# A change to a kernel

A Trainium2 kernel in Tile. Each change is traced through the code before it is run; then its result is given, and at the end why.

## The inputs

From the reference program:

~~~python
D_MODEL = 2048
BATCH = 1
SEQ = 256
DEPTH = 2
N_MIXERS = 2
N_LAYERS_A = (DEPTH + N_MIXERS - 1) // N_MIXERS
N_LAYERS_B = DEPTH // N_MIXERS
CHUNK = 64
EPS = 1e-6
A_HEADS = 8
A_DV = D_MODEL // A_HEADS
A_DK = A_DV // 2
A_QK = A_HEADS * A_DK
A_V = A_HEADS * A_DV
A_IN = 2 * A_QK + 2 * A_V + 4 * A_HEADS
B_EXPAND = 128
B_HEADS = D_MODEL // B_EXPAND
B_DK = B_EXPAND
B_DV = D_MODEL // B_HEADS
B_F = B_HEADS * B_DK
B_V = B_HEADS * B_DV
B_IN = 3 * B_F + 2 * B_V
D_FF = 5504
CONV_W = 3
kernel_name = "hybrid_mlstm_hgrn2_convglu_encoder"
_drawn_inputs = setup_inputs
def setup_inputs(seed: int = 0) -> dict:
    key = jax.random.key(seed)
    ks = jax.random.split(key, 20)
    f32 = jnp.float32
    nrm = lambda k, shape, scale: jax.random.normal(k, shape, f32) * scale
    i_bias = -3.0 + 0.1 * jax.random.normal(ks[0], (N_LAYERS_A, 2, A_HEADS), f32)
    f_bias = jnp.linspace(3.0, 6.0, A_HEADS, dtype=f32) + 0.1 * jax.random.normal(ks[1], (N_LAYERS_A, 2, A_HEADS), f32)
    b_gate = jnp.stack([i_bias[:, 0], f_bias[:, 0], i_bias[:, 1], f_bias[:, 1]], axis=1).reshape(N_LAYERS_A, 4 * A_HEADS)
    return {
        "x": jax.random.normal(ks[2], (BATCH, SEQ, D_MODEL), f32),
        "norm_mix_g": 1.0 + nrm(ks[3], (DEPTH, D_MODEL), 0.02),
        "norm_ffn_g": 1.0 + nrm(ks[4], (DEPTH, D_MODEL), 0.02),
        "mlstm_w_in": nrm(ks[5], (N_LAYERS_A, D_MODEL, A_IN), D_MODEL ** -0.5),
        "mlstm_b_gate": b_gate,
        "mlstm_head_g": 1.0 + nrm(ks[6], (N_LAYERS_A, A_V), 0.02),
        "mlstm_w_out": nrm(ks[7], (N_LAYERS_A, A_V, D_MODEL), A_V ** -0.5),
        "hgrn_w_in": nrm(ks[8], (N_LAYERS_B, D_MODEL, B_IN), D_MODEL ** -0.5),
        "hgrn_lb": nrm(ks[9], (DEPTH, B_F), 0.5),
        "hgrn_head_g": 1.0 + nrm(ks[10], (N_LAYERS_B, B_V), 0.02),
        "hgrn_w_out": nrm(ks[11], (N_LAYERS_B, B_V, D_MODEL), B_V ** -0.5),
        "ffn_w_up": nrm(ks[12], (DEPTH, D_MODEL, 2 * D_FF), D_MODEL ** -0.5),
        "ffn_conv_w": nrm(ks[13], (DEPTH, CONV_W, D_FF), CONV_W ** -0.5),
        "ffn_conv_b": nrm(ks[14], (DEPTH, D_FF), 0.02),
        "ffn_w_down": nrm(ks[15], (DEPTH, D_FF, D_MODEL), D_FF ** -0.5),
        "final_g": 1.0 + nrm(ks[16], (D_MODEL,), 0.02),
    }
def setup_inputs(seed=0):
    import zlib
    import numpy as np
    out = dict(_drawn_inputs(seed))
    spreads = {}
    factors = {'mlstm_head_g': 3.77,
     'hgrn_head_g': 21.318,
     'ffn_conv_b': 3.556,
     'final_g': 8.444,
     'norm_ffn_g': 3.522}
    for name, (base, spread) in spreads.items():
        noise = np.random.default_rng([zlib.crc32(name.encode()), seed]).standard_normal(out[name].shape)
        drawn = base * np.exp(spread * noise) if base else spread * noise
        out[name] = __import__('jax').numpy.asarray(drawn.astype(out[name].dtype))
    for name, factor in factors.items():
        out[name] = (out[name] * factor).astype(out[name].dtype)
    return out
~~~

## The kernel

This version passes the check below. Parts that the changes do not touch are left out, as marked.

~~~python
from contextlib import ExitStack
import numpy as np
import concourse.bass as bass
import concourse.tile as tile
from concourse import mybir
F32 = mybir.dt.float32
F32R = mybir.dt.float32r
I32 = mybir.dt.int32
AF = mybir.ActivationFunctionType
ALU = mybir.AluOpType
PSUM = bass.MemoryType.PSUM
P = 128
T = 256
D = 2048
KT = D // P
FT = 5504 // P
FA = 22
FB = FT - FA
AH = 8
BH = 16
EPS = 1e-6
QSCALE = 128 ** -0.5
BIG = 1.0e4
NEG = -3.0e38
_COLS = [
    ("mix_g", 2 * KT), ("ffn_g", 2 * KT), ("a_head_g", KT), ("b_head_g", KT),
    ("lb", 2 * KT), ("b_gate", 1), ("conv_b", 2 * FT), ("conv_w", 2 * 3 * FT),
]
OFF, _n = {}, 0
for _name, _w in _COLS:
    OFF[_name] = _n
    _n += _w
NPP = _n
STEP = 1.9
SPREAD = 2.4
LOOK = 3
RAW = 3
WB = 4
MORE = 2
MIX = 5
# ... lines 41 to 49 stand in the diff
QUAD = 32
TMS = (0, 4, 8, 11, 15, 18, 21)
LEVELS = (1, 2, 4, 8, 16, 32, 64)
FINE = 5
C_ID, C_MF, C_MB, C_SUM, C_LV = 0, 128, 384, 640, 768
MASKS = C_LV - C_MF
NCST = C_LV + FINE * QUAD
def trunk_kernel(ctx, tc, xT, x_d, fg_d, pp_d, cst_d, w_gate, w_first, w_aq, w_ak, w_av, w_ao, w_aout, w_ao2,
                 w_bq, w_bv, w_bg, w_bout, w_bo2, w_up, w_d0, w_d1, w_d3, out, mscr, tscr):
    nc = tc.nc
    act, dve, pool, pe = nc.scalar, nc.vector, nc.gpsimd, nc.tensor
    keep = ctx.enter_context(tc.tile_pool(name="keep", bufs=1))
    wpool = ctx.enter_context(tc.tile_pool(name="wpool", bufs=1))
    ev = ctx.enter_context(tc.tile_pool(name="ev", bufs=1))
    psm = ctx.enter_context(tc.tile_pool(name="psm", bufs=4, space=PSUM))
    psa = ctx.enter_context(tc.tile_pool(name="psa", bufs=4, space=PSUM))
    pp = keep.tile([P, NPP], F32, name="pp")
    ident = keep.tile([P, P + 32], F32, name="ident")[:, 0:P]
    ones = keep.tile([P, P], F32, name="ones")
    pad = keep.tile([P, 8], F32, name="pad")
    hmx = keep.tile([P, 2], F32, name="mhalf")
    hm = keep.tile([P, 2, D], F32, name="hm")
    def col(name, i):
        o = OFF[name] + i
        return pp[:, o:o + 1]
    def aux(name):
        return psa.tile([P, 512], F32, tag="aux", name=name)
    class Side:
        def __init__(self):
            self.now, self.jobs = 0.0, []
        def push(self, gen):
            self.jobs.append([gen, self.now])
# ... lines 82 to 86 left out
        def tick(self, dt):
            self.now += dt
            for job in list(self.jobs):
                if job[1] <= self.now:
                    self.step(job)
        def until(self, ready):
            while not ready():
                assert self.jobs
                for job in list(self.jobs):
# ... lines 96 to 98 left out
    side, held = Side(), []
    class Chunk:
        def __init__(self, kind, src, nk, x, done, before=None, last=False, swap=(), first=False, paced=False, fixed=False):
            self.last, self.swap, self.first, self.paced, self.fixed = last, swap, first, paced, fixed
            self.kind, self.src, self.nk, self.x, self.done, self.before = kind, src, nk, x, done, before
            self.width = {"fm": 256, "tm": 512, "st": 512}[kind]
    pin = tc.keep_in_program_order
    turns = dict(w=0, t=0)
    def load_raw(src, b0, b1, start=nc.sync.dma_start):
        raw = wpool.tile([P, 2048], F32, tag="raw", bufs=RAW, name="raw")
        start(raw[:, :b1 - b0], src[:, b0:b1])
        return raw
    def split_weights(chunks):
        def parts(r, m, pin=lambda ins: ins, more=None):
# ... lines 113 to 117 left out
            wh, wl = (where.tile([P, 1024], F32R, tag=n, bufs=bufs, name=n) for n in ("wh", "wl"))
            pin(act.copy(wh[:, :m], r))
            pin(dve.tensor_tensor(wl[:, :m], r, wh[:, :m].bitcast(F32), ALU.subtract))
            return wh, wl
        first, loaded = chunks[0], []
        raws = first.load(loaded, chunks[1])
        for k in range(KT):
            for i in range(k, k + 2 if k else 1) if k % 2 == 0 else ():
                first.x(i, pin)
            wh, wl = parts(raws[k], 512, pin)
            if k == 1:
                first.x(1, pin)
            yield wh, wl, 1
        for ch in chunks[1:]:
# ... lines 132 to 135 left out
            for b0 in range(0, total, 2048):
                b1 = min(total, b0 + 2048)
                raw = loaded.pop(0) if loaded else load_raw(ch.src, b0, b1, late if ch.paced else nc.sync.dma_start)
                for c0 in range(0, b1 - b0, 1024):
                    m = min(1024, b1 - b0 - c0)
                    at = b0 + c0 if ch is chunks[1] else total
                    if at == 0:
                        first.gate()
                    if at < LOOK * 1024:
                        wh, wl = parts(raw[:, c0:c0 + m], m, pin)
                    elif ch is chunks[2] and b0 == c0 == 0:
                        wh, wl = parts(raw[:, c0:c0 + m], m, first.behind_v)
                    else:
                        wh, wl = parts(raw[:, c0:c0 + m], m)
# ... lines 150 to 155 left out
    def split_squares(ch, parts):
        units, raws, kept = (ch.nk + 1) // 2, {}, {}
        side.until(lambda: all(ch.waits))
        def raw(u):
            if u not in raws and u < units:
                n = 1536 if u in ch.stored else min(2048, 1024 * ch.nk - 2048 * u)
                raws[u] = load_raw(ch.src, 2048 * u, 2048 * u + n)
# ... lines 163 to 167 left out
        def combine(u):
            r, T = raw(u), temporary(ch.pool, "T")
            B11, B22, B21, B12 = (r[:, j * 512:(j + 1) * 512] for j in range(4))
            T2, T3, T4 = (T[:, j * 512:(j + 1) * 512] for j in range(3))
            for x, y, out in ((B12, B22, T3), (B12, B11, B12), (B22, B12, T2), (B21, T2, T4)):
                dve.tensor_tensor(out, x, y, ALU.subtract)
            kept[u] = T
        for u in range(units):
            r = raw(u)
            yield *parts(r[:, 0:1024], 1024, more=ch.pool), 1
            if u + 1 in ch.seven and u + 1 not in ch.stored:
                combine(u + 1)
            if u in ch.seven:
# ... lines 181 to 183 left out
            if u in ch.seven:
                yield *parts(kept[u][:, 1024:1536], 512, more=ch.pool), 1
    def banks():
        return [psm.tile([P, 512], F32, tag="mm", name="mm") for _ in range(2)]
    def squares_by_seven(ch, fetch, ready):
        P1, P6, P7, P5 = psm_ = banks() + banks()
        C11, C12, C21, C22 = psa_ = [aux("pc") for _ in range(4)]
        begun = set()
        held.append(ch)
        def product(ps, x, w, stop, pin=lambda ins: ins, bank=None):
            (xh, xl), (wh, wl) = x, w
            bank = bank or id(ps)
            for i, (a, b) in enumerate(((xh, wh), (xh, wl), (xl, wh))):
                pin(pe.matmul(ps, a, b, start=bank not in begun, stop=stop and i == 2))
# ... lines 198 to 202 left out
        def ending(u0):
            while len(ready) < ch.nk - 2 * u0:
                fetch()
            for t in range(2):
                c, todo, left = (C11, C12, C21, C22)[2 * t:2 * t + 2], [], iter(ready)
                for k in range(2 * u0, ch.nk, 2):
                    p, x0 = next(left)[:2], half(ch.x(k), t)
                    todo += [(0, x0, block(p, 0))]
                    if k + 1 == ch.nk:
                        todo += [(1, x0, block(p, 1))]
                        break
                    q, x1 = next(left)[:2], half(ch.x(k + 1), t)
                    todo += [(1, x1, block(p, 1)), (0, x1, block(q, 0)), (1, x0, block(q, 1))]
                if t:
                    todo.sort(key=lambda o: o[0])
                end = [max(i for i, o in enumerate(todo) if o[0] == j) for j in range(2)]
                tail = [o for o in todo if o[0]] if t else []
                for i, (j, x, w) in enumerate(todo[:len(todo) - len(tail)]):
                    product(c[j], x, w, i == end[j], pin)
                if t:
                    rest, n = psm.tile([P, 512], F32, tag="mm", name="rest"), len(tail) - 1
                    for i, (_, x, w) in enumerate(tail):
                        product(c[1][:, 0:256], x, [v[:, 0:256] for v in w], i == n, pin, id(c[1]))
                    for i, (_, x, w) in enumerate(tail):
                        product(rest[:, 0:256], x, [v[:, 256:512] for v in w], i == n, pin, id(rest))
                    c = (*c, rest)
                ch.half(c, t)
        units, last = (ch.nk + 1) // 2, max(ch.seven)
        alone = max(set(range(units)) - set(ch.seven))
        for u in range(units):
            if ch.last and u == units - END:
                ending(u)
                held.pop()
                return
            fetch()
            p = ready.pop(0)
            end = u == units - 1
            if 2 * u + 1 == ch.nk:
                x = ch.x(2 * u)
                for ps, t, w in ((C11, 0, 0), (C12, 0, 1), (C21, 1, 0), (C22, 1, 1)):
                    product(ps, half(x, t), block(p[:2], w), True)
                side.tick(2.7)
                break
            x0, x1 = ch.x(2 * u), ch.x(2 * u + 1)
            A11, A21, A12, A22 = half(x0, 0), half(x0, 1), half(x1, 0), half(x1, 1)
            def products(*them):
                for ps, x, w in them:
                    product(ps, x, w, u == last if ps in psm_ else end)
                    side.tick(0.65)
            def piece():
                fetch()
                q = ready.pop(0)[:2]
                return block(q, 0), block(q, 1)
            B11, B22 = block(p[:2], 0), block(p[:2], 1)
            if u in ch.seven:
                S1, S3, S2, S4 = ch.sums(u)
                products((P1, A11, B11))
                if not end:
                    products((C12, S4, B22))
# ... lines 262 to 281 stand in the diff
        held.pop()
        ch.done(psa_)
    def stream(chunks):
        pieces = split_weights(chunks)
        ready = []
        def fetch():
            p = next(pieces, None)
            if p is not None:
                ready.append(p)
        for _ in range(LOOK):
            fetch()
        for ch in chunks:
            if ch.before:
                ch.before()
            if ch.kind == "st":
                squares_by_seven(ch, fetch, ready)
                continue
            ps = banks()
            k = 0
            while k < ch.nk:
                fetch()
                wh, wl, n = ready.pop(0)
                if ch.kind == "fm":
                    ops = [(kk, f, part) for kk in range(n) for f in range(2) for part in "hl"]
                    for i in ch.swap:
                        i -= 2 * k
                        if 0 <= i < 2 * n - 1:
                            ops[2 * i + 1:2 * i + 3] = ops[2 * i + 2], ops[2 * i + 1]
                    hold = pin if ch.fixed else lambda ins: ins
                    for kk, f, part in ops:
                        x = ch.x(k + kk)
                        c = kk * ch.width + f * P
                        if part == "h":
                            hold(pe.matmul(ps[f], wh[:, c:c + P], x, start=k + kk == 0, stop=False))
                            continue
                        if f:
                            side.tick(0.65)
                        hold(pe.matmul(ps[f][:, 0:T], wl[:, c:c + P], x[:, 0:T], start=False, stop=k + kk == ch.nk - 1))
                    k += n
                    continue
                for kk in range(n):
                    x = ch.x(k)
                    st, sp = k == 0, k == ch.nk - 1
                    c = slice(kk * 512, (kk + 1) * 512)
                    ops = [(t, i) for t in range(2) for i in range(3)]
                    if ch.first and k in (0, 2):
                        ops.sort(key=lambda o: (0, 2, 1)[o[1]])
                    for t, i in ops:
                        a, w = ((0, wh), (0, wl), (T, wh))[i]
                        pe.matmul(ps[t], x[:, a + t * P:a + (t + 1) * P], w[:, c], start=st and i == 0, stop=sp and i == 2)
                    side.tick(1.3)
                    k += 1
            ch.done(ps)
    def split(dst, src, gcol, pin=lambda ins: ins):
        pin(act.activation(dst[:, 0:T], src, AF.Copy, scale=gcol))
        pin(dve.scalar_tensor_tensor(dst[:, T:2 * T], src, gcol, dst[:, 0:T].bitcast(F32), ALU.mult, ALU.subtract))
    def fm_sum(mp, ps, dst):
        b = mp.tile([P, T], F32, tag="b", bufs=3, name="b")
        act.copy(b, ps[:, T:2 * T])
        dve.tensor_tensor(dst, ps[:, 0:T], b, ALU.add)
    def fm_scaled(mp, ps, R, dst, scale=None):
        fm_sum(mp, ps, dst)
        if scale is None:
            dve.tensor_tensor(dst, dst, R, ALU.mult)
        else:
# ... lines 347 to 352 stand in the diff
            self.xs, self.rc_, self.R_ = [None] * KT, None, None
        def take(self, k, src, g=None, *pin):
            self.xs[k] = keep.tile([P, 2 * T], F32R, tag=f"xt{k}", name=f"xt{k}")
            split(self.xs[k], src, col(self.g, self.o + k) if g is None else g, *pin)
        def squares(self, c, pin=lambda ins: ins):
            if c == 0:
                self.ss = ev.tile([P, 2, 4], F32, tag="ss8", bufs=2, name="ss8")
            cs = slice(512 * c, 512 * c + 512)
            for t in range(2):
                square(hm[:, t, cs], self.ss[:, t, c:c + 1], pin)
        def total(self, pin=lambda ins: ins):
            ss = self.ss
            pin(dve.tensor_tensor(ss[:, :, 0:2], ss[:, :, 0:2], ss[:, :, 2:4], ALU.add))
            pin(dve.tensor_tensor(ss[:, :, 0:1], ss[:, :, 0:1], ss[:, :, 1:2], ALU.add))
        def add(self, c):
            self.squares(c)
            side.push(self.turn(c))
        def turn(self, c):
            yield 2.5
            while held and not held[-1].rest:
                yield 1.0
            for k0 in (4 * c, 4 * c + 2):
                pz = psm.tile([P, 512], F32, tag="mm", name="pz") if held else aux("pz")
                for k in (k0, k0 + 1):
                    for t in range(2):
                        o = (k - k0) * T + t * P
                        pe.transpose(pz[:, o:o + P], hm[:, t, k * P:(k + 1) * P], ident)
                for k in (k0, k0 + 1):
                    self.take(k, pz[:, (k - k0) * T:(k - k0 + 1) * T])
                yield 1.0
            if c == 3:
                self.total()
                self.finish()
                self.spread()
        def finish(self):
            sums = [self.ss[:, t, 0:1] for t in range(2)]
            rc = ev.tile([P, 2], F32, tag="rc", bufs=2, name="rc")
            for t in range(2):
                dve.tensor_scalar(rc[:, t:t + 1], sums[t], 1.0 / D, EPS, ALU.mult, ALU.add)
# ... lines 392 to 398 stand in the diff
            for t in range(2):
                pe.matmul(pr[:, t * P:(t + 1) * P], ones[:, 0:P], dg[:, t * P:(t + 1) * P], start=True, stop=True)
            self.R_ = ev.tile([P, T], F32, tag="R", bufs=1, name="R")
            act.copy(self.R_, pr[:, 0:T])
        @property
        def R(self):
            side.until(lambda: self.R_ is not None)
            return self.R_
        @property
        def rc(self):
            side.until(lambda: self.rc_ is not None)
            return self.rc_
        def x(self, k):
            side.until(lambda: self.xs[k] is not None)
            return self.xs[k]
    class FinalNorm:
        def begin(self, mp):
            small = mp.tile([P, 64], F32, name="fss")
            self.ss = small[:, 0:8].rearrange("p (a b) -> p a b", a=2)
            self.rc = small[:, 8:10]
        def load(self):
            self.g = [keep.tile([P, 512], F32, tag=f"xt{c}", name=f"fg{c}") for c in range(4)]
            for c in range(4):
                pool.dma_start(self.g[c], fg_d[:, c * 512:(c + 1) * 512].broadcast_to([P, 512]))
        def add(self, c):
            cs = slice(512 * c, 512 * c + 512)
            for t in range(2):
                square(hm[:, t, cs], self.ss[:, t, c:c + 1])
            side.push(self.scale(c))
        def scale(self, c):
# ... lines 429 to 465 left out
    def square(src, total, pin=lambda ins: ins):
        jk = ev.tile([P, 512], F32, tag="jk", bufs=1, name="jk")
        pin(act.activation(jk, src, AF.Square, accum_out=total))
    def head_scale(ss, width):
        rs = ev.tile([P, 2], F32, tag="rs", bufs=6, name="rs")
# ... lines 471 to 473 left out
    def project(wsrc, nk, x, norm):
        def done(c):
            def f_(ps):
# ... lines 477 to 479 left out
                if norm is not None:
                    norm.add(c)
            return f_
        return [Chunk("tm", wsrc(c), nk, x, done(c)) for c in range(4)]
    def slot(j, name, more=None):
        where = keep if j < KT else more
        return where.tile([P, 2 * T], F32R, tag=f"yt{j}", name=f"{name}{j}")
    def token_sums(mp, i, a, b, S, last=None):
        m = 384 if last else 512
        sx = mp.tile([P, 2 * m], F32R, tag=f"sx{i}", name="sx")
        for i, (x, y, op) in enumerate(((a[:, P:T], b[:, P:T], ALU.add), (a[:, P:T], a[:, 0:P], ALU.subtract),
                                        (S[:, 0:P], a[:, 0:P], ALU.subtract), (b[:, 0:P], S[:, 2 * P:3 * P], ALU.subtract))):
            dve.tensor_tensor(S[:, i * P:(i + 1) * P], x, y, op)
        act.copy(sx[:, 0:m], S[:, 0:m])
        dve.tensor_tensor(sx[:, m:2 * m], S[:, 0:m], sx[:, 0:m].bitcast(F32), ALU.subtract)
        if last:
            act.copy(last[0], S[:, m:512])
            dve.tensor_tensor(last[1], S[:, m:512], last[0].bitcast(F32), ALU.subtract)
        return [(sx[:, i * P:(i + 1) * P], sx[:, m + i * P:m + (i + 1) * P]) for i in range(m // P)] + ([last] if last else [])
    def pair(src, nk, c0, x, sums, norm, seven):
        def part(t, c):
            o = 512 * (c0 + c)
            return hm[:, t, o:o + 512]
        def mid(ps):
            P1, P6, P7, P5 = ps
            u = ev.tile([P, 512], F32, tag="jk", bufs=1, name="u")
            act.copy(u, P1)
            dve.tensor_tensor(part(0, 0), part(0, 0), P1, ALU.add)
            dve.tensor_tensor(u, u, P6, ALU.add)
            dve.tensor_tensor(part(0, 1), part(0, 1), P5, ALU.add)
            dve.tensor_tensor(part(0, 1), part(0, 1), u, ALU.add)
            dve.tensor_tensor(part(1, 1), part(1, 1), P5, ALU.add)
            dve.tensor_tensor(u, u, P7, ALU.add)
            pool.tensor_tensor(part(1, 0), part(1, 0), u, ALU.add)
            pool.tensor_tensor(part(1, 1), part(1, 1), u, ALU.add)
        def done(ps):
            for c in range(2):
                for t in range(2):
                    h = part(t, c)
                    dve.tensor_tensor(h, h, ps[2 * t + c], ALU.add)
                if norm is not None and c == 0:
                    norm.add(c0)
            if norm is not None:
                side.push(second())
        def second():
            yield 3.0
            norm.add(c0 + 1)
        ch = Chunk("st", src, nk, x, done)
        ch.mid, ch.seven, ch.sums = mid, seven, sums
        ch.stored, ch.waits, ch.pool, ch.ends, ch.rest = {}, (), None, False, False
        return ch
    def prepare(tiles, todo, first, period, finished, start, ahead):
        loaded = []
        def load(i):
            if i < len(todo):
                r = tiles(i)
                for j in range(2):
# ... lines 537 to 542 stand in the diff
            load(1)
        for i, (_, dst) in enumerate(todo):
# ... lines 545 to 551 stand in the diff
            if ahead:
                load(i + 2)
            yield period / 3
            if not ahead:
                load(i + 1)
        finished.append(True)
    early = ([], []), ([], [])
    def prepare_early(mp, layer, first, period):
        todo, finished = early[layer]
        side.push(prepare(lambda i: [mp.tile([P, 1024], F32, tag=f"p{j}", name="praw") for j in range(2)],
                          todo, first, period, finished, late, False))
    def store(ch, src, u, todo):
        ch.stored[u] = tscr[turns["t"]]
        turns["t"] += 1
        todo.append((src[:, 2048 * u:2048 * (u + 1)], ch.stored[u]))
    def mixed(w, w2, x, norm, close, layer=None):
        c0, _, _, c3 = project(lambda c: w[c // 3], KT, x, norm)
        op, SX, first = ExitStack(), {}, c0.done
        def sums(u):
            side.until(lambda: u in SX)
            return SX[u]
        two = pair(w2, KT, 1, x, sums, norm, SEVEN_MIX)
        if layer is not None:
            for u in SEVEN_MIX:
                store(two, w2, u, early[layer][0])
            two.waits = [early[layer][1]]
        def token():
            for i, u in enumerate(SEVEN_MIX):
                f = temporary(two.pool, "f")
                for j in range(2):
                    y = x(2 * u + j).bitcast(F32)
                    dve.tensor_tensor(f[:, j * T:(j + 1) * T], y[:, 0:T], y[:, T:2 * T], ALU.add)
                SX[u] = token_sums(two.pool, i, f[:, 0:T], f[:, T:2 * T], f[:, 2 * T:4 * T])
                yield 5.0
        def done(ps):
            side.drain()
            close()
            two.pool = op.enter_context(tc.tile_pool(name="op", bufs=1))
            two.pool.tile([P, LEAD], F32, name="lead")
            first(ps)
            side.push(token())
        c0.done, c3.before = done, op.close
        return [c0, two, c3]
    def mlstm(norm, nxt):
# ... lines 596 to 605 left out
        box = {}
        def load(loaded, follower):
            raws = [keep.tile([P, 512], F32, tag=f"yt{k}", name=f"raw{k}") for k in range(KT)]
            def w(k):
                pin(nc.sync.dma_start(raws[k], w_first[:, k * 512:(k + 1) * 512]))
# ... lines 611 to 616 left out
            for k in range(2, KT, 2):
                pin(nc.sync.dma_start(gx[:, KT + k * T:KT + (k + 2) * T], xT[:, KT + k * T:KT + (k + 2) * T]))
# ... lines 619 to 621 left out
            for b in (0, 2048):
                r = wpool.tile([P, 2048], F32, tag="raw", bufs=RAW, name="raw")
                loaded.append(r)
                for c in (0, 1024):
                    late(r[:, c:c + 1024], follower.src[:, b + c:b + c + 1024])
# ... lines 627 to 633 left out
        def first_x(k, pin=None):
            if pin is not None:
                norm.take(k, hx[:, k], gx[:, k:k + 1], pin)
            return norm.xs[k]
        def begin():
# ... lines 639 to 641 left out
            mp = box["mp"] = stack.enter_context(tc.tile_pool(name="ml", bufs=1))
# ... lines 643 to 646 left out
        def gates(gs):
            with tc.tile_pool(name="gt", bufs=1) as gp:
                R = norm.R
                gz = gp.tile([P, T], F32, name="gz")
                pg = aux("pg")
                pe.matmul(pg[:, 0:T], SUM, gs, start=True, stop=True)
# ... lines 653 to 664 left out
                dve.scalar_tensor_tensor(e, u, 1.0, e, ALU.subtract, ALU.subtract)
                dve.reciprocal(u, u)
                dve.tensor_tensor(e, e, u, ALU.mult)
                dve.tensor_tensor(lf, xf, l, ALU.subtract)
# ... lines 669 to 674 left out
                scan(B[f_, 126::-1], ones[f_, 0:127], lf[f_, 127:0:-1], 0.0, ALU.mult, ALU.subtract)
                scan(B[b_, 127::-1], ones[b_, 0:128], lf[b_, 127::-1], 0.0, ALU.mult, ALU.add)
                scan(B[b_, 129:256], ones[b_, 0:127], lf[b_, 128:255], 0.0, ALU.mult, ALU.subtract)
# ... lines 678 to 680 left out
                dve.tensor_tensor(C[:, 1:T + 1], gz[0:H], B, ALU.subtract)
                dve.tensor_tensor(C[f_, 0:1], lf[f_, 0:1], B[f_, 0:1], ALU.subtract)
                dve.tensor_tensor(C[b_, T + 1:T + 2], lf[b_, T - 1:T], B[b_, T - 1:T], ALU.subtract)
# ... lines 684 to 687 left out
                def turn():
# ... lines 689 to 692 left out
                    act.copy(box["cc"], pt[:, 0:P].rearrange("p (a b) -> p a b", a=2))
# ... lines 694 to 701 left out
        def two_parts(ps, name, scale=None):
            z = box["mp"].tile([P, T], F32, tag="qk", bufs=2, name="qk")
            zs = box["mp"].tile([P, 2 * T], F32R, tag=name, bufs=2, name=name)
            fm_scaled(box["mp"], ps, norm.R, z, scale)
            act.copy(zs[:, 0:T], z)
            dve.tensor_tensor(zs[:, T:2 * T], z, zs[:, 0:T].bitcast(F32), ALU.subtract)
            return zs
        def weights(hd):
# ... lines 710 to 714 left out
            W = mp.tile([P, 768], F32, tag="W", bufs=2, name="W")
            for lo, hi, s, dr, t0, mk in segs:
                cs = cc[:, s, dr * 32 + hd:dr * 32 + hd + 1]
                dve.scalar_tensor_tensor(W[:, lo:hi], Mb[:, dr, t0:t0 + hi - lo], cs, mk, ALU.subtract, ALU.max)
            act.activation(W, W, AF.Exp, scale=-1.0)
            return W
        def head(st, j):
            mp, emn = box["mp"], box["emn"]
            hd = 2 * st["pr"] + j
            q, k, V, W = st["q"][j], st["k"][j], st["V"], st["W"][j]
# ... lines 725 to 728 left out
            for lo, hi, s, dr, t0, mk in segs:
                dve.tensor_tensor(W[:, lo:hi], W[:, lo:hi], S[:, s * T + t0:s * T + t0 + hi - lo], ALU.mult)
            Wh = mp.tile([P, 768], F32R, tag="Wh", bufs=2, name="Wh")
            Wl = mp.tile([P, 768], F32R, tag="Wl", bufs=2, name="Wl")
            act.copy(Wh, W)
            dve.tensor_tensor(Wl, W, Wh.bitcast(F32), ALU.subtract)
# ... lines 735 to 752 left out
            for t in range(2):
                jk = ev.tile([P, 512], F32, tag="jk", bufs=1, name="jk")
                act.activation(jk[:, 0:T], y[:, t], AF.Square, accum_out=ss[:, t:t + 1])
# ... lines 756 to 774 left out
        chunks = []
        for pr in range(AH // 2):
            st = dict(pr=pr, y=[None, None], W=[None, None])
            def done_v(ps, pin=lambda ins: ins, st=st):
                Vh, Vl = box["V"]
                for t in range(2):
                    v, sc = ps[t].rearrange("p (a b) -> p a b", a=2), norm.rc[:, t:t + 1]
                    pin(act.activation(Vh[:, t, :, 0:256], v, AF.Copy, scale=sc))
                    pin(dve.scalar_tensor_tensor(Vl[:, t, :, 0:256], v, sc, Vh[:, t, :, 0:256].bitcast(F32),
                                                 ALU.mult, ALU.subtract))
                st["V"] = (Vh, Vl)
            def done_q(ps, st=st):
                st["q"] = [two_parts(ps[j], "q", QSCALE) for j in range(2)]
                for j in range(2):
                    st["W"][j] = weights(2 * st["pr"] + j)
            def done_k(ps, st=st):
                st["k"] = [two_parts(ps[j], "k") for j in range(2)]
                for j in range(2):
                    side.push(head(st, j))
            def done_o(ps, st=st):
                sg = box["mp"].tile([P, 2, 512], F32, tag="sg", bufs=1, name="sg")
                for t in range(2):
                    act.activation(sg[:, t], ps[t], AF.Sigmoid, scale=norm.rc[:, t:t + 1])
                st["sg"] = sg
                side.push(finish(st))
            def gate():
                pin(dve.tensor_tensor(gw, gw, gx[:, 0:KT].unsqueeze(2).broadcast_to([P, KT, GATES]), ALU.mult))
            def sums():
                for c in range(4):
                    norm.squares(c, pin)
                norm.total(pin)
            def done_first(ps, done_v=done_v):
                pq = aux("pq")
                for k in range(KT):
                    o = k % 4 * GATES
                    pin(pe.matmul(pq[o:o + GATES, 0:T], gw[:, k], hx[:, k], start=k < 4, stop=k >= KT - 4))
                gs = ev.tile([P, 512], F32, tag="jk", name="gs")[:, 0:T]
                act.copy(gs, pq[:, 0:T])
                startup.close()
                begin()
                norm.finish()
                done_v(ps, note)
                side.push(start(gs))
                prepare_early(box["mp"], 0, 62.0, 25.0)
            last = {}
            def note(ins):
                last[ins.ins.engine] = ins.ins.name
                return pin(ins)
            def behind_v(ins):
                tc.add_manual_dep(ins.ins, last[ins.ins.engine],
                                  mybir.DependencyInfo(mybir.DependencyClass.NoSync, mybir.DependencyReason.DATA),
                                  reason="order")
                return ins
            def start(gs):
                yield 6.0
                norm.spread()
                yield 1.0
                gates(gs)
            if pr == 0:
                chunks.append(Chunk("tm", w_first, KT, first_x, done_first, first=True))
                chunks[0].load, chunks[0].gate, chunks[0].sums, chunks[0].behind_v = load, gate, sums, behind_v
            else:
                chunks.append(Chunk("tm", w_av[pr - 1], KT, norm.x, done_v, paced=True))
            chunks.append(Chunk("fm", w_aq[pr], KT, norm.x, done_q, swap=((), (2,), (1,), (2,))[pr], paced=pr > 0))
            chunks.append(Chunk("fm", w_ak[pr], KT, norm.x, done_k, paced=pr > 0))
            chunks.append(Chunk("tm", w_ao[pr], KT, norm.x, done_o, paced=pr > 0))
        def yx(k):
            side.until(lambda: YT[k] is not None)
            return YT[k]
        return chunks + mixed(w_aout, w_ao2, yx, nxt, stack.close)
    def hgrn(norm, nxt):
        YT = [None] * KT
        stack = ExitStack()
        box = {}
        def begin():
            mp = box["mp"] = stack.enter_context(tc.tile_pool(name="hg", bufs=1))
# ... lines 851 to 860 left out
            for i in range(2):
                dve.tensor_tensor(t0[:, i], raw[:, i], t1, ALU.subtract)
# ... lines 863 to 868 left out
            dve.tensor_tensor(lb, lb, t0[:, 0], ALU.subtract)
            dve.tensor_scalar(oml, lb, -1.0, 1.0, ALU.mult, ALU.add)
        def blocks(z, h):
            return bass.AP(z.tensor, z.offset, [list(z.ap[0]), [640, 2], [2 * h, T // (2 * h)], [T + h, 2], [1, h]])
        def gview(g, n, h):
            return bass.AP(g.tensor, g.offset + 1, [list(g.ap[0]), [n, 2], [2, n // 2], [n - 1, 2], [0, h]])
        def take(hd, what, ps):
            mp = box["mp"]
            st = heads[hd]
            if what == 0:
                st["q"] = mp.tile([P, T], F32, tag="q", bufs=2, name="q")
                fm_scaled(mp, ps, norm.R, st["q"], box["oml"][:, hd:hd + 1])
# ... lines 881 to 885 left out
            KZ, QZ, G = st["QK"][:, 0:512], st["QK"][:, 640:1152], st["G"]
            z = mp.tile([P, T], F32, tag="z", bufs=2, name="z")
            fm_scaled(mp, ps, norm.R, z)
# ... lines 889 to 900 left out
        def head(hd):
# ... lines 902 to 905 left out
            QK = st["QK"]
# ... lines 907 to 910 left out
            def gather(h):
# ... lines 912 to 917 left out
                act.copy(m, blocks(QK, h))
# ... lines 919 to 924 left out
            def both(ps):
# ... lines 926 to 931 left out
            for li, h in enumerate(LEVELS):
                two, by = blocks(QK, h), gview(G, n, h)
                for j in range(2):
                    dve.tensor_tensor(two[:, j], two[:, j], by[:, j], ALU.mult)
                if h < 64:
                    ms.append(gather(2 * h))
# ... lines 938 to 940 left out
                    G = G2
# ... lines 942 to 952 left out
            for j in range(4):
                o = slice(j * QUAD, (j + 1) * QUAD)
                act.copy(AD[o], both(pa[o, 0:T])[:, :, o])
            for i in range(FINE):
                dve.copy_predicated(AD, mask[i], both(pd[:, i * 64:(i + 1) * 64]))
            act.copy(AT, pa.rearrange("p (a b) -> p a b", a=4))
            for j in range(4):
                o = slice(j * QUAD, (j + 1) * QUAD)
                act.copy(AT[o, 0:2, o], AD[o])
# ... lines 962 to 972 left out
            act.copy(y, py[:, 0:T])
            for t in range(2):
                jk = ev.tile([P, 512], F32, tag="jk", bufs=1, name="jk")
                act.activation(jk[:, 0:P], y[:, t * P:(t + 1) * P], AF.Square, accum_out=ss[:, t:t + 1])
# ... lines 977 to 994 left out
        heads = [dict() for _ in range(BH)]
        chunks, vs, gs, fs = [], [], [], []
        for qd in range(BH // 4):
            four = dict()
            def done_v(ps, four=four):
                four["V"] = box["mp"].tile([P, 2, 512], F32, tag="V", bufs=1, name="V")
                for t in range(2):
                    act.activation(four["V"][:, t], ps[t], AF.Copy, scale=norm.rc[:, t:t + 1])
            def done_g(ps, four=four, qd=qd):
                sg = four["sg"] = box["mp"].tile([P, 2, 512], F32, tag="sg", bufs=1, name="sg")
                for t in range(2):
                    act.activation(sg[:, t], ps[t], AF.Sigmoid, scale=norm.rc[:, t:t + 1])
                    dve.scalar_tensor_tensor(sg[:, t], ps[t], norm.rc[:, t:t + 1], sg[:, t], ALU.mult, ALU.mult)
                side.push(finish(qd, four))
            vs.append(Chunk("tm", w_bv[qd], KT, norm.x, done_v, begin if qd == 0 else None, paced=True))
            gs.append(Chunk("tm", w_bg[qd], KT, norm.x, done_g, paced=True))
            for i in range(6):
# ... lines 1012 to 1016 left out
                fs.append(Chunk("fm", w_bq[n], KT, norm.x, done_i, swap=(2, 13) if n in TMS else (4, 15), paced=True))
            for j in range(4):
                heads[4 * qd + j]["qd"] = four
        for n, ch in enumerate(fs):
            if n in TMS:
                i = TMS.index(n)
                chunks.append((vs, gs)[i % 2][i // 2])
            chunks.append(ch)
        chunks.append(gs[3])
# ... lines 1026 to 1028 left out
        return chunks + mixed(w_bout, w_bo2, yx, nxt, stack.close, 1)
    def ffn(layer, norm, nxt):
        stack = ExitStack()
        ending = isinstance(nxt, FinalNorm)
        box = {}
        chunks, pairs, lists = [], [], []
        def begin():
            box["mp"] = stack.enter_context(tc.tile_pool(name="ff", bufs=1))
            box["mp"].tile([P, LEAD], F32, name="lead")
            for ch in pairs:
                ch.pool = box["mp"]
            if ending:
                nxt.begin(box["mp"])
        def done_up(f, i, GT, SX, seven, other):
            def go(ps):
                mp, R = box["mp"], norm.R
                avc = temporary(mp, "avc")
                a, v, c = (avc[:, j * T:(j + 1) * T] for j in range(3))
                for z, p in ((a, ps[0]), (v, ps[1])):
                    act.copy(z, p[:, T:2 * T])
                    dve.tensor_tensor(z, p[:, 0:T], z, ALU.add)
                av = avc[:, 0:2 * T].rearrange("p (a b) -> p a b", a=2)
                dve.tensor_tensor(av, av, R.unsqueeze(1).broadcast_to([P, 2, T]), ALU.mult)
                cw = [col("conv_w", (layer * 3 + w) * FT + f) for w in range(3)]
                act.activation(c, a, AF.Identity, bias=col("conv_b", layer * FT + f), scale=cw[1])
                dve.scalar_tensor_tensor(c[:, 1:T], a[:, 0:T - 1], cw[0], c[:, 1:T], ALU.mult, ALU.add)
                dve.scalar_tensor_tensor(c[:, 0:T - 1], a[:, 1:T], cw[2], c[:, 0:T - 1], ALU.mult, ALU.add)
                act.activation(c, c, AF.Gelu)
                dve.tensor_tensor(c, c, v, ALU.mult)
                g = slot(i, "g", mp)
# ... lines 1059 to 1073 stand in the diff
        for part, (f0, nf) in enumerate(((0, FA), (FA, FB))):
            GT, SX, todo, finished, sevens = [], {}, [], [], SEVEN[2 * layer + part]
            lists.append((todo, finished))
            def prep(todo=todo, finished=finished, nf=nf):
                if not pairs[0].pool:
# ... lines 1079 to 1093 stand in the diff
                    if n:
                        ch.waits.append(finished)
                    left = left[n:]
                assert not left
# ... lines 1098 to 1107 stand in the diff
                    chunks[-2].before, chunks[-1].half = nxt.load, nxt.half
                else:
                    chunks[-1].ends = True
        return chunks, stack.close
    pool.memset(ones, 1.0)
    pool.memset(hmx, -0.5)
    pool.memset(pad, 0.0)
    pool.memset(pad[:, 0:4:2], 1.0)
    idle = aux("idle")
    for i in range(90):
        o = i % 4 * QUAD
        pe.matmul(idle[o:o + QUAD, 0:53], ones[:, 0:QUAD], ones[:, 0:53], start=True, stop=True)
    n0, n1, n2, n3 = Norm("mix_g", 0), Norm("ffn_g", 0), Norm("mix_g", KT), Norm("ffn_g", KT)
    nf = FinalNorm()
    chunks = mlstm(n0, n1)
    c, close0 = ffn(0, n1, n2)
    chunks += c
    c = hgrn(n2, n3)
    b = c[0].before
    def swap():
        close0()
        b()
    c[0].before = swap
    chunks += c
    c, close1 = ffn(1, n3, nf)
    chunks += c
    stream(chunks)
    close1()
def _cols(w, width):
    K, N = w.shape
# ... lines 1138 to 1151 left out
        same = (s // (2 * h) == t // (2 * h)) & (s // h != t // h)
        c[:, C_LV + i * QUAD:C_LV + (i + 1) * QUAD] = same[:QUAD, :QUAD][np.arange(P) % QUAD]
    return c
def layout(x, norm_mix_g, norm_ffn_g, mlstm_w_in, mlstm_b_gate, mlstm_head_g, mlstm_w_out, hgrn_w_in, hgrn_lb,
# ... lines 1156 to 1177 left out
    return dict(
# ... lines 1179 to 1181 left out
        pp=np.ascontiguousarray(np.concatenate([parts[n] for n, _ in _COLS], axis=1)),
# ... lines 1183 to 1194 left out
def build(nc, ins, out_shape=(2, P, D), **kw):
    ap = {k: nc.dram_tensor("in_" + k, a.shape, mybir.dt.from_np(a.dtype), kind="ExternalInput").ap()
          for k, a in ins.items()}
    out = nc.dram_tensor("out", out_shape, F32, kind="ExternalOutput").ap()
    mscr = nc.dram_tensor("mscr", (64, T), F32, kind="Internal").ap()
    tscr = nc.dram_tensor("tscr", (len(SEVEN_MIX) + sum(len(s) for pairs in SEVEN for s in pairs), P, 2048), F32, kind="Internal").ap()
# ... lines 1201 to 1206 left out
def kernel(**inputs):
    import concourse.bacc as bacc
    from concourse.bass_utils import run_bass_kernel_spmd
    ins = layout(**inputs)
    nc = bacc.Bacc("TRN2", target_bir_lowering=False, num_devices=1, dynamic_dma_scratch_size=SCRATCH)
    build(nc, ins)
    r = run_bass_kernel_spmd(nc, [{"in_" + k: a for k, a in ins.items()}], core_ids=[0])
    got = r.results[0]["out"]
    return np.ascontiguousarray(got).reshape(1, T, D)
~~~

## The check

Each version is built for the chip and then run in the instruction-level simulator with its race detector on. The run must end, and the outputs must be finite and agree with the reference within bounds. A version can fail by a data race, a semaphore race, a deadlock, NaN or inf, wrong values, a read of memory that it has not written, or a refusal by the build. The simulator fills memory that was never written with NaN and refuses most reads of bytes that still belong to an earlier tile. Tile gives a tile its slot at its first write; tiles of one tag take their slots in the order in which the code first writes them, while other ready work may be reordered; a deadlock over slots is found when the kernel is built. The race detector takes semaphore waits and drains, with what follows from them, as order. Queue order serves between TensorE's matmuls and transposes, except in the row-tile case below; on another engine it does not order a compute instruction's write after an earlier compute instruction's read, whatever the distance. It also counts as data races, when nothing orders them, two engines on one PSUM bank and 32-partition quadrant, reads included; two matmuls from different row tiles of one tiling mode into one bank and quadrant; and two Pool instructions in which different Q7 cores both read or both write the same 16 partitions, the cores being counted from each operand's start partition. A wait on an engine's compute instruction covers its earlier compute instructions. Most reads of SBUF or PSUM bytes last written under another tensor's name are refused, padding included.

## Change 1, to the kernel above

~~~diff
--- before.py
+++ after.py
@@ -41,9 +41,10 @@
 LEAD = 48
 TEMP = 3
 GATES = 4 * AH
-SEVEN = (range(1, 11), range(1, 11)), (range(1, 10), range(1, 9)), (range(1, 11), range(1, 11)), (range(1, 10), range(1, 8))
+SEVEN = (range(1, 10), range(1, 11)), (range(1, 9), range(1, 9)), (range(1, 10), range(1, 11)), (range(1, 9), range(1, 8))
+FLY = (2,), (5,), (2,), ()
 FIRST = 6
-SPLIT = 2, 1
+SPLIT = (0, 2, 5), (0, 2, 5)
 END = 3
 SCRATCH = 4096
 SEVEN_MIX = (2, 4, 6)
@@ -262,20 +263,21 @@
                 T2, T3 = piece()
                 products((P6, S2, T2), (P7, S3, T3))
                 B21, T1 = piece()
+                if not end:
+                    products((C11, A12, B21))
                 products((P5, S1, T1))
+                T4, _ = piece()
+                if not end:
+                    products((C21, A22, T4))
                 if u == last:
                     ch.mid(psm_)
                     ch.rest = ch.ends
                 if end:
-                    products((C12, S4, B22))
-                products((C11, A12, B21))
-                T4, _ = piece()
-                products((C21, A22, T4))
+                    products((C12, S4, B22), (C11, A12, B21), (C21, A22, T4))
                 continue
             B21, B12 = piece()
-            both = [(C11, (A11, B11), (A12, B21)), (C12, (A11, B12), (A12, B22)),
-                    (C21, (A21, B11), (A22, B21)), (C22, (A21, B12), (A22, B22))]
-            for ps, (x, w), (y, v) in [both[i] for i in ((3, 1, 0, 2) if u == 0 else range(4))]:
+            for ps, (x, w), (y, v) in ((C11, (A11, B11), (A12, B21)), (C12, (A11, B12), (A12, B22)),
+                                       (C21, (A21, B11), (A22, B21)), (C22, (A21, B12), (A22, B22))):
                 product(ps, x, w, False)
                 product(ps, y, v, end or ps is C22 and u == alone)
                 side.tick(1.3)
@@ -347,6 +349,8 @@
             dve.scalar_tensor_tensor(dst, dst, scale, R, ALU.mult, ALU.mult)
     def late(dst, src):
         tc.keep_in_program_order(nc.sync.dma_start(dst, src))
+    def aside(dst, src):
+        tc.keep_in_program_order(pool.dma_start(dst, src))
     class Norm:
         def __init__(self, gname, goff):
             self.g, self.o = gname, goff
@@ -392,7 +396,7 @@
             pool.tensor_tensor(rc, rc, hmx, ALU.pow)
             self.rc_ = rc
         def spread(self):
-            dg = ev.tile([P, T], F32, tag="dg", bufs=1, name="dg")
+            dg = ev.tile([P, 512], F32, tag="jk", bufs=1, name="dg")[:, 0:T]
             for t in range(2):
                 dve.tensor_scalar(dg[:, t * P:(t + 1) * P], ident, self.rc_[:, t:t + 1], None, ALU.mult)
             pr = aux("pr")
@@ -537,6 +541,7 @@
                     start(r[j], todo[i][0][:, j * 1024:(j + 1) * 1024])
                 loaded.append(r)
         put = start if ahead else nc.sync.dma_start
+        hold = pin if ahead else lambda ins: ins
         yield first
         load(0)
         if ahead:
@@ -545,7 +550,7 @@
             yield period / 2
             B11, B22, B21, B12 = (loaded[i][j // 2][:, j % 2 * 512:(j % 2 + 1) * 512] for j in range(4))
             for x, y, out in ((B12, B22, B22), (B12, B11, B12), (B11, B22, B11), (B21, B11, B21)):
-                dve.tensor_tensor(out, x, y, ALU.subtract)
+                hold(dve.tensor_tensor(out, x, y, ALU.subtract))
                 yield period / 24
             for j in range(2):
                 put(dst[:, j * 1024:(j + 1) * 1024], loaded[i][j])
@@ -1059,15 +1064,12 @@
                 act.copy(g[:, 0:T], c)
                 dve.tensor_tensor(g[:, T:2 * T], c, g[:, 0:T].bitcast(F32), ALU.subtract)
                 GT.append(g)
-                if i % 2 and i // 2 in seven:
-                    n = seven.index(i // 2)
+                if i % 2 and (i // 2 in seven or i // 2 in other):
+                    n = i // 2 - 1
                     z = GT[i - 1][:, P:T], GT[i - 1][:, T + P:2 * T]
-                    if i // 2 not in other:
-                        if "spare" not in SX:
-                            SX["spare"] = [mp.tile([P, 768], F32R, tag=f"sx{len(seven)}", name="sx"), 0]
-                        o = SX["spare"][1]
-                        z = [SX["spare"][0][:, o + j * P:o + (j + 1) * P] for j in range(2)]
-                        SX["spare"][1] += T
+                    if not (i // 2 in seven and i // 2 in other):
+                        y = mp.tile([P, T], F32R, tag="sy", name="sy")
+                        z = y[:, 0:P], y[:, P:T]
                     SX[i // 2] = token_sums(mp, n, box["c"], c, avc[:, 0:2 * T], z)
                 box["c"] = c
             return go
@@ -1079,15 +1081,15 @@
                     begin()
                 side.push(prepare(lambda i: [box["mp"].tile([P, 1024], F32, tag=("wh", "wl")[i % 2], bufs=MORE, name="praw")
                                              for _ in range(2)],
-                                  todo, 18.0, (nf * 10.4 - 26.0) / len(todo), finished, pool.dma_start, True))
+                                  todo, 18.0, (nf * 10.4 - 26.0) / len(todo) - 2.5, finished, aside, True))
             for i in range(nf):
                 chunks.append(Chunk("fm", w_up[layer, f0 + i], KT, norm.x, done_up(f0 + i, i, GT, SX, *sevens),
                                     prep if i == 0 else None,
                                     swap=(0, 2) if part and i == 0 else (3,) if f0 + i == 1 else (), paced=True,
                                     fixed=part + i > 0))
-            def two(src, c0, norm, seven, shares, GT=GT, SX=SX, nf=nf):
+            def two(src, c0, norm, seven, fly, shares, GT=GT, SX=SX, nf=nf):
                 ch = pair(src, nf, c0, lambda k: GT[k], lambda u: SX[u], norm, seven)
-                ch.waits, left = [], list(seven)
+                ch.waits, left = [], [u for u in seven if u not in fly]
                 for n, (todo, finished) in zip(shares, [early[layer]] + lists):
                     for u in left[:n]:
                         store(ch, src, u, todo)
@@ -1098,10 +1100,10 @@
                 pairs.append(ch)
                 return ch
             w0, w1 = w_d0[layer][:, f0 * 1024:(f0 + nf) * 1024], w_d3[layer] if part else w_d1[layer]
-            m, n = map(len, sevens)
-            chunks.append(two(w0, 0, nxt if part else None, sevens[0], (0, 0, m) if part else (FIRST, m - FIRST)))
-            chunks.append(two(w1, 2, nxt if part and not ending else None, sevens[1],
-                              (0, SPLIT[layer], n - SPLIT[layer]) if part else (0, n)))
+            fly = FLY[2 * layer + part]
+            m, n = (len(set(seven) - set(fly)) for seven in sevens)
+            chunks.append(two(w0, 0, nxt if part else None, sevens[0], fly, (0, 0, m) if part else (FIRST, m - FIRST)))
+            chunks.append(two(w1, 2, nxt if part and not ending else None, sevens[1], fly, SPLIT[layer] if part else (0, n)))
             if part:
                 chunks[-1].last = ending
                 if ending:
~~~

### Trace

1. The diff, hunk by hunk.
- Constants: `SEVEN` shrinks, `FLY` names units not stored, and `SPLIT` becomes triples.
- `squares_by_seven`: product order into banks C11, C12, C21, C22 and P5; the `u == 0` order is dropped.
- `aside`: a Pool DMA kept in program order.
- `spread`: `dg` moves from tag `dg` to tag `jk` of pool `ev`, shape [P, 512], bufs=1, first 256 columns used.
- `prepare`: DVE subtracts pinned when `ahead`.
- `done_up`: `sx{n}` index is `i // 2 - 1`; a new tag `sy`, [P, 256].
- `prep`: the period loses 2.5 and the DMAs go through `aside`.
- `two`: `fly` units are left out of the shares.

2. Shares. Layer 0 part 0: first pair 9 units less one fly = 8, shares (6, 2); second 10 less one = 9, shares (0, 9). Part 1: 7 with (0, 0, 7), and 7 with (0, 2, 5). Layer 1 part 0 repeats 8 and 9. Layer 1 part 1: `FLY` is `()`, 8 with (0, 0, 8), 7 with (0, 2, 5). `assert not left` holds every time. `tscr` is sized from all of `SEVEN`, more than is stored, so its index stays in range.

3. Periods. List 0 holds 2 + 9 + 2 = 13, so (228.8 - 26)/13 - 2.5 = 13.1. List 1 holds 12 in layer 0: 13.5; in layer 1, 13: 12.3. All are positive, and `side.until(lambda: all(ch.waits))` forces completion anyway.

4. A fly unit. Does it have prepared operands? `if u + 1 in ch.seven and u + 1 not in ch.stored: combine(u + 1)` runs for unit 2 during unit 1. It writes T2, T3, T4 to a temporary of `ch.pool`, which `begin` sets, and T1 in place of B12. `raw(u)` loads 2048 columns, as it is not stored. The signs match `prepare`: T2 = B11 - (B12 - B22), T4 = B21 - T2. The lines that yield the middle pieces and define `temporary` are left out; `combine` itself serves the first mixer in the passing code.

5. Products. For nk = 22 with range(1, 10): last = 9, alone = 10. Unit 9 stops the P banks and calls `mid`; unit 10 takes the plain path with `end` true and stops all four C banks. For range(1, 11): alone = 0, so C22 stops at unit 0, and no later printed seven-product writes C22. For nk = 21, unit 10 is the half unit, stopping all four. In a non-final seven-unit the pieces popped are p, (T2,T3), (B21,T1), T4, as before. In the final one, C12 with B22 comes after T4 is popped. Could the held p starve the slots? The C12 matmul needs only p and `S4`, both written earlier, and none of the later pieces, so p is released. That closes.

6. `token_sums`. Part 0 unit 10 is only in the second range, so it takes `sy`; layer 1 part 1 unit 8 likewise. At most one `sy` per part. `n` spans 0 to 9. `act.copy(last[0], ...)` and the DVE subtract write both 128-column halves, each before it is read. `GT[i - 1]` is overwritten only when both pairs use the unit, so the plain path keeps A21. That closes.

7. Pinned preparation. For one trip: load 0, load 1, four subtracts, two puts, load 2 into the `wh` slots that item 0 held. Load 2 waits on the puts of item 0, which are earlier in the pinned order. No cycle follows from the printed lines.

8. `dg` in tag `jk`. Who else lives in that single slot when `spread` runs? Four users are printed: `square`, the head squares, `u` in `mid`, and in `done_first`:
`gs = ev.tile([P, 512], F32, tag="jk", name="gs")[:, 0:T]`, written by `act.copy(gs, pq[:, 0:T])`.
Pool `ev` has bufs=1, and all other printed `jk` tiles say bufs=1, so there is one slot. Is `gs` dead before `dg`? `done_first` pushes `start(gs)`:
`yield 6.0`, `norm.spread()`, `yield 1.0`, `gates(gs)`.
So `spread` is traced first. Its first `dve.tensor_scalar(dg[:, 0:P], ...)` needs the `jk` slot. The printed read of `gs` is in `gates`: `pe.matmul(pg[:, 0:T], SUM, gs, start=True, stop=True)`, traced afterwards. Therefore `dg` cannot get its slot until that matmul has run.

9. Could the scheduler run the `pg` matmul ahead of `spread`, so that the slot comes free? Its data does not come from `dg`. But `pg = aux("pg")` and, in `spread`, `pr = aux("pr")`; both are tag `aux` of `psa`. Tiles of one tag are first written in code order, so `pg` may not be first written before `pr`. The first write of `pr` is `pe.matmul(pr[:, t * P:(t + 1) * P], ones[:, 0:P], dg[...])`, which reads `dg`. The four PSUM slots do not help, since the restriction is on first-write order.
The cycle is:
- the `dg` write waits for the release of `gs`;
- the release of `gs` waits for the `pg` matmul;
- the first write of `pg` waits for the first write of `pr`;
- the `pr` matmul waits for `dg`.

10. Could another route break it? `norm.R` in `gates` runs `side.until`, but `R_` is set only inside `spread`, already traced. No earlier copy of `gs` is printed, and `gates` takes `gs` straight into the matmul. The old tag `dg` was separate, so `dg` could be written while `gs` was live; that is exactly what the hunk removes. The later norms reach `spread` from `turn` without a `gs`: their `jk` users are `square` junk and `u`, whose readers come before the next `jk` tile in the code, so only the first norm is caught.

11. Weighing. Shares, product order, fly units and `sy` close on the printed lines; the pinned Pool queue shows no cycle. The `jk` slot is a certain cycle at the start of the first layer, on every schedule, because slot order and the tag's first-write order leave no choice. The forecast is a deadlock over slots, found when the kernel is built, before any value or race could be judged.

Verdict before the run: it deadlocks (chance of passing: 4 in 100).

### Result

The version deadlocked.

~~~text
DeadlockException: Deadlock detected!
Tile dg_578 (needed by I-579, InstTensorScalarPtr from kernel.py::401) is waiting for a slot of tag 'jk' of pool 'ev' (bufs=1); all of that tag's slots are held by gs_494.
Tile qk_780 (needed by I-784, InstTensorTensor from kernel.py::343) is waiting for a slot of tag 'qk' (without tag= or offset=, a tile's tag is its name) of pool 'ml' (bufs=2); all of that tag's slots are held by qk_660, qk_668.
Tile mm_1237 (needed by I-1243, InstMatmult from kernel.py::317) is waiting for a slot of tag 'mm' (without tag= or offset=, a tile's tag is its name) of pool 'psm' (bufs=4); all of that tag's slots are held by mm_1069, mm_1070, mm_694, mm_695.
Tile wh_1265 (needed by I-1267, InstTensorCopy from kernel.py::120) is waiting for a slot of tag 'wh' (without tag= or offset=, a tile's tag is its name) of pool 'wpool' (bufs=4); all of that tag's slots are held by wh_1183, wh_1199, wh_1217, wh_1239.
Tile raw_1429 (needed by I-1430, InstDMACopy from kernel.py::351) is waiting for a slot of tag 'raw' (without tag= or offset=, a tile's tag is its name) of pool 'wpool' (bufs=3); all of that tag's slots are held by raw_1263, raw_1305, raw_1383.
If the tiles on a line above must be live at the same time, raise bufs= for their tag or give some of them another tag.
  line 1214, in kernel: build(nc, ins)
  line 1203, in build: with tile.TileContext(nc, schedule_with_timeline_sim=True) as tc:
~~~

## Trying a fix

Steps 8 and 9 name the fault: `dg_578`, at I-579, waits for the one `jk` slot of `ev` that `gs_494` holds. A repair must keep `gs` out of `jk` without new space; tag `R`, unused until after the `pr` matmuls, fits.

~~~diff
--- before.py
+++ after.py
@@ -814,5 +814,5 @@
                     o = k % 4 * GATES
                     pin(pe.matmul(pq[o:o + GATES, 0:T], gw[:, k], hx[:, k], start=k < 4, stop=k >= KT - 4))
-                gs = ev.tile([P, 512], F32, tag="jk", name="gs")[:, 0:T]
+                gs = ev.tile([P, T], F32, tag="R", bufs=1, name="gs")
                 act.copy(gs, pq[:, 0:T])
                 startup.close()
~~~

`dg` then waits only for finished squares. The `R_` copy waits for the `pg` matmul, which needs `gs` and a third or fourth `aux` slot, not `R_`, so the cycle opens. Tag `R` already has [P, T], so no space is added. The risk is an unprinted later read of `gs` in `gates` that depends on `R`, or a second fault in the reordered products or pinned preparation that the build deadlock hid; the printed lines show neither, so passing is likely. Chance of passing: 77 in 100.

The patched version passed the check.

The run confirms that the cycle is gone: `dg` keeps `jk`, and no hunk of the change was taken back. The patch cures the fault. It adds one order: the first copy into `R_` now waits for the `pg` matmul. The run does not prove each hunk alone, and it was not on a chip. The forecast on unprinted reads of `gs` was a guess. The try's "must keep `gs` out of `jk`" was too strict: giving `dg` a tag of its own again would also break the cycle, but it would take that hunk back.

## Why change 1 failed

By the check's text, tiles of one tag are first written in code order. A one-slot tag passes to its next tile only after the last use, read or write, of the present one; the message shows that wait. In the kernel before the change, `dg` had a tag of its own, so it could be written while `gs` still waited for its reader in `gates`. Giving `gs` tag `R` restores that separation.

On a chip. The build stops while the instructions are being ordered, so no program exists and nothing reaches a chip.

The trace in hindsight. Steps 8 and 9 decided it. The message confirms who holds the `jk` slot; it does not print the `aux` edge of step 9, which rests on the code.

Step 6 is false in "only in the second range, so it takes `sy`; layer 1 part 1 unit 8 likewise": there the ranges are `range(1, 9), range(1, 8)`, so unit 8 is only in the first. It still takes `sy`.

Step 4 rested on the left-out yields and `temporary`. The shares, list lengths and periods of steps 2 and 3 recount. The patched version keeps all of those changes and passes, so together they hold in the simulator.

To carry over. When a tile is moved into a one-slot tag, find the tile that holds the slot at that point and its last use in code order. If that use is traced after the new tile's first write, check whether anything makes it wait for the new tile: data, a pinned order, or, as here, another tag's slots or first-write order.
